# A change to a kernel

A Trainium2 kernel in Tile. Each change is traced through the code before it is run; then its result is given, and at the end why.

## The inputs

From the reference program:

~~~python
D_MODEL = 2048
BATCH = 1
SEQ = 128
DEPTH = 2
DEC_BATCH = 1
DEC_SEQ = 512
PAST_LEN = 128
GRID_W = 64
HEAD_DIM = 128
A_HEADS = 8
A_KV_HEADS = 2
A_WINDOW = 128
A_BLOCK = 128
B_HEADS = 8
NA_ROWS_MAX = 8
NA_COLS = 16
NA_QCOLS = 16
NA_KCOLS = 32
C_HEADS = 8
C_DK = D_MODEL // C_HEADS
C_DV = D_MODEL // C_HEADS
C_CHUNK = 128
Q_BLOCK = 128
ROPE_THETA = 10000.0
EPS = 1e-6
N_EVEN = (DEPTH + 1) // 2
N_ODD = DEPTH // 2
A_Q = A_HEADS * HEAD_DIM
A_KV = A_KV_HEADS * HEAD_DIM
B_W = B_HEADS * HEAD_DIM
EVEN_WIDTH = A_Q + B_W
EVEN_IN = A_Q + 2 * A_KV + 3 * B_W + EVEN_WIDTH
C_WIDTH = C_HEADS * C_DV
ODD_IN = 2 * C_HEADS * C_DK + 2 * C_WIDTH
RPB_R = 2 * NA_ROWS_MAX - 1
RPB_C = 2 * NA_COLS - 1
kernel_name = "hybrid_diffusion_prefix_step"
_drawn_inputs = setup_inputs
def setup_inputs(seed: int = 0) -> dict:
    key = jax.random.key(seed)
    ks = jax.random.split(key, 24)
    f32 = jnp.float32
    nrm = lambda k, shape, s: jax.random.normal(k, shape, f32) * s
    base_dec = jnp.log(-jnp.log1p(-(2.0 ** (-5.0 - jnp.arange(C_HEADS, dtype=f32)))))
    return {
        "x_prompt": nrm(ks[0], (BATCH, SEQ, D_MODEL), 1.0),
        "x_sample": nrm(ks[1], (DEC_BATCH, DEC_SEQ, D_MODEL), 1.0),
        "c": nrm(ks[2], (DEC_BATCH, D_MODEL), 1.0),
        "cache_a_k": nrm(ks[3], (DEC_BATCH, N_EVEN, A_KV_HEADS, PAST_LEN, HEAD_DIM), 1.0),
        "cache_a_v": nrm(ks[4], (DEC_BATCH, N_EVEN, A_KV_HEADS, PAST_LEN, HEAD_DIM), 1.0),
        "cache_b_k": nrm(ks[5], (DEC_BATCH, N_EVEN, B_HEADS, PAST_LEN, HEAD_DIM), 1.0),
        "cache_b_v": nrm(ks[6], (DEC_BATCH, N_EVEN, B_HEADS, PAST_LEN, HEAD_DIM), 1.0),
        "state_ret_f": nrm(ks[7], (DEC_BATCH, N_ODD, C_HEADS, C_DK, C_DV), 0.5),
        "state_ret_b": nrm(ks[8], (DEC_BATCH, N_ODD, C_HEADS, C_DK, C_DV), 0.5),
        "c_ctx": nrm(ks[9], (D_MODEL,), 1.0),
        "w_ada": nrm(ks[10], (DEPTH, D_MODEL, 3 * D_MODEL), 0.5 * D_MODEL ** -0.5),
        "b_ada": nrm(ks[11], (DEPTH, 3 * D_MODEL), 0.01),
        "norm_pre": 1.0 + nrm(ks[12], (DEPTH, D_MODEL), 0.05),
        "norm_post": 1.0 + nrm(ks[13], (DEPTH, D_MODEL), 0.05),
        "w_in_even": nrm(ks[14], (N_EVEN, D_MODEL, EVEN_IN), D_MODEL ** -0.5),
        "w_out_even": nrm(ks[15], (N_EVEN, EVEN_WIDTH, D_MODEL), EVEN_WIDTH ** -0.5),
        "a_sink": nrm(ks[16], (N_EVEN, A_HEADS), 0.5),
        "na_rpb": nrm(ks[17], (N_EVEN, B_HEADS, RPB_R, RPB_C), 0.1),
        "w_in_odd": nrm(ks[18], (N_ODD, D_MODEL, ODD_IN), D_MODEL ** -0.5),
        "w_out_odd": nrm(ks[19], (N_ODD, C_WIDTH, D_MODEL), C_WIDTH ** -0.5),
        "ret_decay_f": base_dec[None] + nrm(ks[20], (N_ODD, C_HEADS), 0.1),
        "ret_decay_b": base_dec[None] + nrm(ks[21], (N_ODD, C_HEADS), 0.1),
        "ret_gn": 1.0 + nrm(ks[22], (N_ODD, C_WIDTH), 0.05),
    }
def setup_inputs(seed=0):
    import zlib
    import numpy as np
    out = dict(_drawn_inputs(seed))
    spreads = {}
    factors = {'a_sink': 8.0, 'na_rpb': 5.885, 'ret_gn': 4.044}
    for name, (base, spread) in spreads.items():
        noise = np.random.default_rng([zlib.crc32(name.encode()), seed]).standard_normal(out[name].shape)
        drawn = base * np.exp(spread * noise) if base else spread * noise
        out[name] = __import__('jax').numpy.asarray(drawn.astype(out[name].dtype))
    for name, factor in factors.items():
        out[name] = (out[name] * factor).astype(out[name].dtype)
    return out
~~~

## The kernel

This version passes the check below. Parts that the changes do not touch are left out, as marked.

~~~python
from collections import deque
from contextlib import ExitStack
import numpy as np
import concourse.bacc as bacc
import concourse.bass as bass
import concourse.tile as tile
from concourse import mybir
from concourse.bass_utils import run_bass_kernel_spmd
F32 = mybir.dt.float32
F32R = mybir.dt.float32r
BF16 = mybir.dt.bfloat16
AF = mybir.ActivationFunctionType
ALU = mybir.AluOpType
PSUM = bass.MemoryType.PSUM
D = 2048
KT = 16
TP = 128
TS = 512
T = TP + TS
GROUPS = ((0, 384), (384, 640))
BOTH = (0, 1)
EPS = 1e-6
SCALE = 128 ** -0.5
NEG = -1e30
# ... lines 25 to 30 stand in the diff
    gates = [n for n in range(16) if n not in FIRST0 and n not in LATE0]
    def gate():
        if gates:
            n = gates.pop(0)
            jobs.append(("W", ("gate", n), 4608 + 128 * n, BOTH))
    jobs = []
    for kv in range(2):
        jobs.append(("W", ("ka", kv), 1024 + 128 * kv, BOTH))
        jobs.append(("W", ("va", kv), 1280 + 128 * kv, BOTH))
# ... lines 40 to 43 left out
    for p in range(4):
        jobs.append(("X", ("vb", p), 3584 + 256 * p, BOTH))
        for h in (2 * p, 2 * p + 1):
            jobs.append(("W", ("kb", h), 2560 + 128 * h, BOTH))
# ... lines 48 to 51 left out
def jobs_out():
    return [("W", ("out", n), 128 * n, (g,)) for g in BOTH for n in range(KT)]
# ... lines 54 to 74 left out
def blocks():
    at, order = {}, []
    for w, kind, _, col, _ in STREAM:
        if (w, kind, col) not in at:
            at[w, kind, col] = len(order)
            order.append((w, kind, col))
    return at, order
# ... lines 82 to 84 left out
class Lane:
    def __init__(self, done, new=1):
        self.q, self.fly, self.done, self.new = deque(), [], done, new
    def add(self, stages, need=()):
        self.q.append((tuple(need), list(stages)))
    def step(self):
        for it in list(self.fly):
            f = it.pop(0)
# ... lines 93 to 96 left out
        for _ in range(self.new):
            if not self.q or any(n not in self.done for n in self.q[0][0]):
                return
            _, stages = self.q.popleft()
            f = stages.pop(0)
# ... lines 102 to 107 left out
def body(tc, io):
    nc = tc.nc
    top = ExitStack()
    top.enter_context(tc.manual_schedule())
    main = top.enter_context(tc.tile_pool(name="main", bufs=1))
    psd = top.enter_context(tc.tile_pool(name="psd", bufs=5, space=PSUM))
    psb = top.enter_context(tc.tile_pool(name="psb", bufs=1, space=PSUM))
    hi = main.tile([128, KT, T], F32R, name="hi")
    lo = main.tile([128, KT, T], F32R, name="lo")
    y = main.tile([128, KT, T], F32, name="y")
    ident = main.tile([128, 128], F32, name="ident")
    ones = main.tile([128, 128], F32, name="ones")
    ones16 = main.tile([128, 1], BF16, name="ones16")
    cols = main.tile([128, 2, 5, KT], F32, name="cols")
    gn = main.tile([128, KT], F32, name="gn")
    sink = main.tile([128, 8], F32, name="sink")
    cvec = main.tile([128, KT, 2], F32, name="cvec")
    mhalf = main.tile([128, 1], F32, name="mhalf")
    sh = [main.tile([128, KT, 2], F32, name=f"sh{l}") for l in range(2)]
    am = [main.tile([128, KT, 2], F32, name=f"am{l}") for l in range(2)]
    gg = [main.tile([128, KT, 2], F32, name=f"gg{l}") for l in range(2)]
# ... lines 129 to 132 left out
    mm = nc.tensor.matmul
    nc.sync.dma_start(y[:, 0:4, :], io["xTp"][:, 0:4, :])
    nc.sync.dma_start(cvec, io["cT"])
    nc.sync.dma_start(cols, io["cols"])
    nc.sync.dma_start(ident, io["ident"])
# ... lines 138 to 140 left out
    def rstd_cols(acc, nt, pool, out, alloc=None):
        ps = alloc() if alloc else bg("T")
        accs = acc if isinstance(acc, list) else [acc]
        for t in range(nt):
            for i, ac in enumerate(accs):
                mm(ps[:, t:t + 1], lhsT=ac[:, 128 * t:128 * t + 128], rhs=ones[:, :1],
                   start=(i == 0), stop=(i == len(accs) - 1))
        v = pool.tile([128, 5], F32, name="msq")
        nc.vector.tensor_scalar(v[:, :nt], ps[:, :nt], 1.0 / D, EPS, op0=ALU.mult, op1=ALU.add)
        nc.gpsimd.tensor_tensor(out[:, :nt], v[:, :nt], mhalf.to_broadcast([128, nt]), op=ALU.pow)
    def rstd_diag(rcol, nt, pool, dg=None):
        if dg is None:
            dg = pool.tile([128, nt, 128], F32, name="rdiag")
        for t in range(nt):
            nc.vector.tensor_scalar(dg[:, t, :], ident, rcol[:, t:t + 1], None, op0=ALU.mult)
        return dg
    def rstd_bc(dg, nt, out, alloc=None):
        for b0 in range(0, nt, 4):
            n = min(4, nt - b0)
            ps = alloc() if alloc else bg("S")
            for t in range(n):
                mm(ps[:, 128 * t:128 * t + 128], lhsT=ones, rhs=dg[:, b0 + t, :], start=True, stop=True)
            nc.scalar.activation(out[:, 128 * b0:128 * (b0 + n)], ps[:, :128 * n], AF.Copy)
    def parts(c0, c1):
        return [(a, b, v) for a, b, v in ((c0, min(c1, TP), 0), (max(c0, TP), c1, 1)) if a < b]
    def unperm(dst, m0, nm):
# ... lines 167 to 173 stand in the diff
        u0 = FIRST_UNIT[BLOCK_AT[w, kind, col]]
        n = UNITS[kind]
        for u in range(n):
            for half in range(2):
# ... lines 178 to 190 stand in the diff
            nc.vector.tensor_tensor(l, r, h.bitcast(F32), op=ALU.subtract)
            halves[s] = (h, l)
# ... lines 193 to 209 stand in the diff
            if u % 8 == 4:
                order.append(("w", u // 8))
        order = deque(order)
        def loads(upto):
            while order and (order[0][0] != "a" or order[0][1] <= upto):
                if order[0][0] == "w" and order[0][1] >= 3 and ("wsplit", order[0][1] - 3) not in done:
                    return
                k, i = order.popleft()
                if k == "a":
                    araw[i] = sraw.tile([128, 1024], F32, name="sraw")
                    nc.sync.dma_start(araw[i], io["ada0"][i])
# ... lines 221 to 239 stand in the diff
            kt, i = divmod(u, 4)
# ... lines 241 to 250 stand in the diff
        h_l, d_l = Lane(done), Lane(done)
        acc = spare[:2]
        def square(kt):
            i = kt % 2
            if kt < 2:
                nc.scalar.activation(acc[i], x[:, kt, :], AF.Square)
            else:
                sq = spare[2 + kt % 3]
                nc.scalar.activation(sq, x[:, kt, :], AF.Square)
                if kt in (8, KT - 4, KT - 2):
                    i = 1
                (nc.vector if i else nc.gpsimd).tensor_tensor(acc[i], acc[i], sq, op=ALU.add)
        rcol = s1.tile([128, 5], F32, name="rcol0")
        rbc = s1.tile([128, T], F32, name="rbc0")
        nst = {}
        def norm_a():
            rstd_cols(acc[0], 5, s1, rcol, dense)
        def norm_b():
            dg = spare[2]
            nst["dg"] = rstd_diag(rcol, 5, s1, dg.rearrange("p (t c) -> p t c", c=128))
        def norm_c():
            rstd_bc(nst["dg"], 5, rbc, dense)
            big, two = [dense() for _ in range(4)], [dense(), bg("O")]
            first_ps.extend([[big[n], two[n // 2][:, 256 * (n % 2):256 * (n % 2) + 256]] for n in range(4)])
            done.add("rbc")
# ... lines 276 to 295 stand in the diff
                done.add(("scaled", kt))
# ... lines 297 to 310 stand in the diff
            def split_x():
                u = x[:, kt, :]
                nc.scalar.activation(hi[:, kt, :], u, AF.Copy)
                nc.vector.tensor_tensor(lo[:, kt, :], u, hi[:, kt, :].bitcast(F32), op=ALU.subtract)
                done.add(("h", kt))
            h_l.add([None, row, turn, mods], [("row", kt)])
            s_l.add([scale_x], ["rbc"] + ([("mods", kt - 1)] if kt > 1 else []))
            w_l.add([split_w], ["rbc", ("w", kt // 2), ("row", kt)] + ([("d", kt - 3)] if kt > 2 else []))
            x_l.add([mod_x, split_x], [("mods", kt), ("scaled", kt)])
            def first_dense(n):
                def f():
                    h, l = wfhl[kt]
                    for p, (wp, xp) in enumerate(((h, hi), (h, lo), (l, hi))):
                        for g, (a, b) in enumerate(GROUPS):
                            mm(first_ps[n][g][:, :b - a], lhsT=wp[:, 128 * n:128 * n + 128], rhs=xp[:, kt, a:b],
                               start=(kt == 0 and p == 0 and (g == 0 or n % 2 == 0)), stop=(kt == KT - 1 and p == 2),
                               skip_group_check=True)
                    if n == 3:
                        wfhl.pop(kt)
                        done.add(("d", kt))
                return f
            d_l.add([None] + [first_dense(n) for n in range(4)], [("h", kt)])
        x_l, s_l, w_l = Lane(done), Lane(done), Lane(done)
        for kt in range(KT):
            queue_h(kt)
        lanes0 = (d_l, s_l, x_l, w_l, h_l)
        def squares(i):
            for kt in range(4 * i, 4 * i + 4):
# ... lines 339 to 357 stand in the diff
            for ln in lanes0:
                ln.step()
        while any(ln.busy() for ln in lanes0):
# ... lines 361 to 374 stand in the diff
    chain = Lane(done)
    adal = Lane(done)
    lanes = [chain, rope, heads, adal]
    ctx = {}
    live = {}
    def step_all():
        for ln in lanes:
            ln.step()
    def room(tag, n, bufs):
        while live.get(tag, 0) + n > bufs:
            assert any(ln.busy() for ln in lanes), tag
            step_all()
        live[tag] = live.get(tag, 0) + n
    def free(tag, n=1):
        live[tag] -= n
    def gate_evac(n, pss, gs, natural, late, pool):
        if late:
            g = pool.tile([128, T], F32, name="qT", bufs=2)
        else:
            g = y[:, n, :]
        for gi in gs:
            ps = pss[gi]
# ... lines 397 to 406 left out
    at = L0.enter_context(tc.tile_pool(name="at", bufs=1))
    AB = {"st": ExitStack()}
    AB["p"] = AB["st"].enter_context(tc.tile_pool(name="at_a", bufs=1))
    cosT = AB["p"].tile([128, TS], F32, name="cosT")
    sinT = AB["p"].tile([128, TS], F32, name="sinT")
    nc.sync.dma_start(cosT, io["cosT"])
    nc.sync.dma_start(sinT, io["sinT"])
    nc.sync.dma_start(sink, io["sink"])
    nc.sync.dma_start(gn, io["gn"])
# ... lines 416 to 431 left out
    def bias_tile(name, src, n):
        if name == ("b", 0):
            AB["st"].close()
            AB["p"] = AB["st"].enter_context(tc.tile_pool(name="at_b", bufs=1))
# ... lines 436 to 438 left out
    def copy_sample(dst, pss, scale=1.0):
        nc.scalar.activation(unperm(dst, 0, 2), perm4(pss[0][:, TP:384]), AF.Copy, scale=scale)
        nc.scalar.activation(unperm(dst, 2, 2), perm4(pss[1][:, :256]), AF.Copy, scale=scale)
    def rope_item(raw, dst, flag):
# ... lines 443 to 446 left out
        def mul():
            nc.vector.tensor_tensor(dst, raw, cosT, op=ALU.mult)
            nc.gpsimd.tensor_tensor(sw, sw, sinT, op=ALU.mult)
# ... lines 450 to 453 left out
    def evac0(role, pss, gs):
# ... lines 455 to 482 left out
        if kind == "va":
# ... lines 484 to 490 left out
            def trs():
# ... lines 492 to 641 left out
        kt = i % KT
# ... lines 643 to 655 left out
    def ada_part(i):
        for v in range(2):
            parts3[i, v] = at.tile([128, 512], BF16, name="adab", bufs=4)
            if i < 2:
                nc.scalar.activation(parts3[i, v], accs[v], AF.Copy)
            else:
                nc.vector.tensor_tensor(parts3[i, v], accs[v], parts3[1, v], op=ALU.subtract)
    def ada_less():
        for v in range(2):
            nc.vector.tensor_tensor(accs[v], accs[v], parts3[0, v], op=ALU.subtract)
    def ada_cols(ids, dst, q4):
        if ids[0] == 0:
            parts3["ps"] = dense()
        ps = parts3["ps"][:, 8 * (ids[0] > 0):]
        for c in range(4):
            for v in range(2):
                for i in ids:
                    mm(ps[:, 2 * c + v:2 * c + v + 1], lhsT=parts3[i, v][:, 128 * c:128 * c + 128], rhs=ones16,
# ... lines 674 to 679 left out
    def ada_fin(l, what, dst):
        for v in range(2):
            d = dst[:, :, v]
            nc.vector.tensor_tensor(d, d, cols[:, l, 2 + what, :], op=ALU.add)
            if what == 1:
                nc.vector.scalar_tensor_tensor(d, d, 1.0, cols[:, l, 0, :], op0=ALU.add, op1=ALU.mult)
            if what == 2:
                nc.vector.tensor_tensor(d, d, cols[:, l, 1, :], op=ALU.mult)
    ada_items = []
    for q, (l, what) in enumerate(((0, 2), (1, 0), (1, 1), (1, 2))):
        dst = {0: sh, 1: am, 2: gg}[what][l]
        for q4 in range(4):
            i0 = KT * (4 * q + q4)
            for n in ADA_UNITS:
                ada_items.append([[lambda i=i0 + j, p=(j == 1 and i0 % KT < 12): ada_unit(i, p) for j in range(n)],
# ... lines 695 to 701 left out
    while i < len(ada_items):
# ... lines 703 to 707 left out
        adal.add([lambda st=st: [f() for f in st] for st in it])
# ... lines 709 to 713 left out
    def evac_out(l, n, pss, gs):
        c = norm_state(l)
        cp = c["pool"]
        for gi in gs:
            a, b = GROUPS[gi]
            w = b - a
            ps = pss[gi]
            if ("acc", gi) not in c:
                c["acc", gi] = cp.tile([128, w], F32, name=f"acc{gi}")
                nc.scalar.activation(c["acc", gi], ps[:, :w], AF.Square)
            else:
                sq = cp.tile([128, 384], F32, name="sq", bufs=2)
                nc.scalar.activation(sq[:, :w], ps[:, :w], AF.Square)
                if n == KT - 1:
                    c["acc", gi] = [c["acc", gi], sq]
                else:
                    nc.gpsimd.tensor_tensor(c["acc", gi], c["acc", gi], sq[:, :w], op=ALU.add)
# ... lines 731 to 737 stand in the diff
    def load_x(l, i):
        if i >= 16:
            return
        c = norm_state(l)
# ... lines 742 to 755 stand in the diff
    def queue_chain(l, gi):
        c = norm_state(l)
        cp = c["pool"]
        a, b = GROUPS[gi]
        w, nt = b - a, (b - a) // 128
        last = l == 1
        dst = io["o_y" if last else "x1"].rearrange("(n p) t -> p n t", p=128)
        st = {}
        def flag(name):
            return lambda: done.add((name, l, gi))
        def n1(acc):
            def f():
                st["rc"] = cp.tile([128, 5], F32, name="rcol", bufs=2)
                rstd_cols(c[acc, gi], nt, cp, st["rc"])
                st["dg"] = rstd_diag(st["rc"], nt, cp)
            return f
        def n2():
            st["rbc"] = cp.tile([128, 384], F32, name="rbc", bufs=2)
            rstd_bc(st["dg"], nt, st["rbc"])
        def res_pair(n):
            v = y[:, n:n + 2, a:b]
            if n == KT - 2:
# ... lines 778 to 780 left out
            def r1():
                for e, i, m in work:
                    e.tensor_tensor(v[:, i:i + m], v[:, i:i + m],
                                    st["rbc"][:, None, :w].to_broadcast([128, m, w]), op=ALU.mult)
# ... lines 785 to 791 left out
        def res(n):
            v = y[:, n, a:b]
            t = {}
            def r1():
                (nc.gpsimd if n % 2 else nc.vector).tensor_tensor(v, v, st["rbc"][:, :w], op=ALU.mult)
            def r2():
                nc.vector.tensor_tensor(v, v, c["x", 8 * gi + n // 2][:, n % 2, :w], op=ALU.add)
            def store():
# ... lines 800 to 811 stand in the diff
                    c["acc2", gi] = cp.tile([128, w], F32, name=f"acc2{gi}")
                    nc.vector.tensor_copy(c["acc2", gi], t["sq"][:, :w])
                elif n == KT - 1:
                    c["acc2", gi] = [c["acc2", gi], t["sq"]]
                    done.add(("acc2", l, gi))
                else:
                    nc.gpsimd.tensor_tensor(c["acc2", gi], c["acc2", gi], t["sq"][:, :w], op=ALU.add)
            return [r1, r2, r3, r4, store]
# ... lines 820 to 826 stand in the diff
                u = t["u"]
                for a2, b2, v in parts(a, b):
                    nc.gpsimd.tensor_scalar(u[:, a2 - a:b2 - a], u[:, a2 - a:b2 - a], am[1][:, n, v:v + 1],
                                            sh[1][:, n, v:v + 1], op0=ALU.mult, op1=ALU.add)
            def h3():
                nc.scalar.activation(hi[:, n, a:b], t["u"][:, :w], AF.Copy)
            def h4():
                nc.vector.tensor_tensor(lo[:, n, a:b], t["u"][:, :w], hi[:, n, a:b].bitcast(F32), op=ALU.subtract)
                if n == KT - 1:
                    done.add(("h1", gi))
            return [h1, h2, h3, h4]
        chain.add([None, n1("acc"), None, n2, flag("rbc")])
        for n in range(0, KT, 2 if last else 1):
# ... lines 840 to 842 left out
        if not last:
            chain.add([None, None, None, n1("acc2"), None, n2, flag("rbc2")], [("acc2", l, gi)])
            for n in range(KT):
                chain.add(hk(n), [("rbc2", l, gi)] if n == 0 else ())
    R = {}
    def open_layer1():
        st = ExitStack()
        R["st"] = st
        R["qkv"] = st.enter_context(tc.tile_pool(name="qkv", bufs=1))
        R["norm"] = ExitStack()
        norm_state(0)["pool"] = R["norm"].enter_context(tc.tile_pool(name="nrm0", bufs=1))
    def open_retention():
        R["norm"].close()
        p = R["pool"] = R["st"].enter_context(tc.tile_pool(name="ret", bufs=1))
        con = p.tile([128, 5, 128], F32, name="rcon")
        nc.sync.dma_start(con, io["rcon"])
        pc = p.tile([128, 2], F32, name="rpc")
        nc.sync.dma_start(pc, io["rpc"])
        dec = p.tile([128, 2, 8], F32, name="dec")
        nc.sync.dma_start(dec, io["dec"])
        lg = p.tile([128, 2, 8], F32, name="lg")
        nc.scalar.activation(lg, dec, AF.Exp)
        nc.vector.tensor_scalar(lg, lg, -1.0, None, op0=ALU.mult)
        kdec = p.tile([128, 2, 8], F32, name="kdec")
        for d in range(2):
            nc.scalar.activation(kdec[:, d, :], lg[:, d, :], AF.Exp, scale=pc[:, d:d + 1])
        cd = p.tile([128, 2, 8], F32, name="cd")
        nc.scalar.activation(cd, lg, AF.Exp, scale=128.0)
        R.update(con=con, lg=lg, kdec=kdec, cd=cd)
# ... lines 872 to 878 stand in the diff
        if kind in ("k", "q"):
            h, d = role[1], role[2]
            t = qkv_tile((kind, h), [128, 2, T], 2 if kind == "k" else 1)
            for gi in gs:
                a, b = GROUPS[gi]
                if gi == 0 or kind == "k":
                    nc.scalar.activation(t[:, d, a:b], pss[gi][:, :b - a], AF.Copy,
                                         scale=1.0 / 16 if kind == "k" else 1.0)
                else:
                    nc.vector.tensor_copy(t[:, d, a:b], pss[gi][:, :b - a])
            if d == 1 and gs[-1] == 1:
                done.add((kind, h))
                if kind == "q" and ("h", h) in R:
# ... lines 892 to 901 stand in the diff
                queue_out(h)
        elif kind == "gate":
            n = role[1]
            for gi in gs:
                a, b = GROUPS[gi]
                chs = [(a + 128 * t, (4, 0, 1, 2, 3)[a // 128 + t]) for t in range((b - a) // 128)]
                if not any(("o", n, ch) in done for _, ch in chs):
                    nc.scalar.activation(y[:, n, a:b], pss[gi][:, :b - a], AF.Silu)
                else:
                    for c0, ch in chs:
                        src = pss[gi][:, c0 - a:c0 - a + 128]
                        if ("o", n, ch) in done:
                            g = R["pool"].tile([128, 128], F32, name="gt", bufs=2)
                            nc.scalar.activation(g, src, AF.Silu)
                            nc.vector.tensor_tensor(y[:, n, c0:c0 + 128], y[:, n, c0:c0 + 128], g, op=ALU.mult)
                        else:
                            nc.scalar.activation(y[:, n, c0:c0 + 128], src, AF.Silu)
                done.update(("g", n, ch) for _, ch in chs)
        else:
            raise ValueError(role)
    def tok(c):
        return slice(0, TP) if c == 4 else slice(TP + 128 * c, TP + 128 * c + 128)
    def queue_states(h):
        c = R["h", h] = {}
        def setup():
            if "pool" not in R:
                open_retention()
# ... lines 929 to 942 stand in the diff
            nc.gpsimd.tensor_tensor(dm, dm, e2, op=ALU.add)
        heads.add([setup], [("k", h), ("v", h)])
        def chunk(ch):
            def trs():
                p = R["pool"]
# ... lines 948 to 990 stand in the diff
        def chunk(ch):
            t = {}
            tk = tok(ch)
            def scores():
                p = R["pool"]
                ps = bg("T")
                q, k = R["q", h], R["k", h]
                for d in range(2):
                    mm(ps[:, :128], lhsT=k[:, d, tk], rhs=q[:, d, tk], start=(d == 0), stop=(d == 1))
# ... lines 1000 to 1007 stand in the diff
                        nc.gpsimd.tensor_tensor(t["q", dr], q[:, :, tk],
                                                c["qd", dr][:, None, :].to_broadcast([128, 2, 128]), op=ALU.mult)
            def outs():
# ... lines 1011 to 1017 stand in the diff
                            mm(o, lhsT=t["q", dr][:, d, :], rhs=S[:, d, :], start=False, stop=(dr == 1 and d == 1))
                if ch == 4:
                    free("v")
                st6 = p.tile([128, 6], F32, name="st6", bufs=2)
                mv = p.tile([128, 4], F32, name="mv", bufs=2)
                nc.vector.bn_stats(st6, o)
# ... lines 1024 to 1033 stand in the diff
                    nc.tensor.transpose(ps[:, 128 * e:128 * e + 128], t["o"][:, 128 * e:128 * e + 128], ident)
                for e in range(2):
                    n = 2 * h + e
                    done.add(("o", n, ch))
                    if ("g", n, ch) not in done:
                        nc.scalar.activation(y[:, n, tk], ps[:, 128 * e:128 * e + 128], AF.Copy, scale=gn[:, n:n + 1])
                    else:
                        nc.vector.scalar_tensor_tensor(y[:, n, tk], ps[:, 128 * e:128 * e + 128], gn[:, n:n + 1],
                                                       y[:, n, tk], op0=ALU.mult, op1=ALU.mult)
            heads.add([scores, outs, fin], [("q", h)] if ch == 0 else ())
        for ch in (0, 1, 2, 3, 4):
            chunk(ch)
    def y_split(k):
        nc.scalar.activation(hi[:, k, :], y[:, k, :], AF.Copy)
        nc.vector.tensor_tensor(lo[:, k, :], y[:, k, :], hi[:, k, :].bitcast(F32), op=ALU.subtract)
# ... lines 1049 to 1051 left out
    for s, sl in enumerate(slots):
# ... lines 1053 to 1057 left out
    pss = None
    def drain(which):
        while any(l.busy() for l in which):
            step_all()
    def X_matmuls(pss, h, l, k0, i, ni, gs):
        for kk in range(2):
            k = k0 + kk
            for p, (xp, wp) in enumerate(((hi, h), (hi, l), (lo, h))):
                for t in range(5):
                    c0 = TP + 128 * t if t < 4 else 0
                    j, o = (t // 2, 256 * (t % 2)) if t < 4 else (2, 0)
                    mm(pss[j][:, o:o + 256], lhsT=xp[:, k, c0:c0 + 128], rhs=wp[:, 256 * kk:256 * kk + 256],
                       start=(i == 0 and kk == 0 and p == 0 and t in (0, 2, 4)),
# ... lines 1071 to 1078 stand in the diff
    ysplit_at = {}
    for base in (end0, end1):
        for i in range(4):
            ysplit_at[base - 3 + i] = range(4 * i, 4 * i + 4)
    s = 0
    while s < NS:
        job, kind, role, gs, unit, half, i, ni, w = slots[s]
        if s == firsts["w_out_even"]:
            drain([rope, heads, adal])
            AB["st"].close()
# ... lines 1089 to 1092 left out
        if s == firsts["w_out_odd"]:
            drain([heads])
            R["st"].close()
            norm1 = ExitStack()
            chain.new = 1
            norm_state(1)["pool"] = norm1.enter_context(tc.tile_pool(name="nrm1", bufs=1))
        if i == 0:
            pss = {}
            if kind == "W":
                for gi in gs:
                    pss[gi] = dense()
            else:
                for j in range(3):
                    pss[j] = dense()
# ... lines 1107 to 1109 left out
        if w == "w_in_odd" and i == 0:
            chain.new = 2
            for gi in gs:
                while ("h1", gi) not in done:
                    step_all()
        h, l = halves.pop(s)
        if kind == "W":
            for kk in range(4):
                k = 4 * i + kk
                for p, (wp, xp) in enumerate(((h, hi), (h, lo), (l, hi))):
                    for gi in gs:
                        a, b = GROUPS[gi]
                        mm(pss[gi][:, :b - a], lhsT=wp[:, 128 * kk:128 * kk + 128], rhs=xp[:, k, a:b],
                           start=(k == 0 and p == 0), stop=(k == KT - 1 and p == 2))
        else:
            X_matmuls(pss, h, l, 2 * i, i, ni, gs)
        if place(s) == 0:
            ahead(s)
        if i == ni - 1:
            if w == "w_in_even":
                evac0(role, pss, gs)
            elif w == "w_in_odd":
                evac1(role, pss, gs)
            else:
                evac_out(0 if w == "w_out_even" else 1, role[1], pss, gs)
        if place(s) == 1:
            ahead(s)
        if s in (end0, end1):
            drain([rope, heads] + ([adal] if s == end0 else []))
# ... lines 1139 to 1143 left out
    top.close()
# ... lines 1145 to 1165 left out
def bias_index():
# ... lines 1167 to 1171 left out
    for b in blk:
# ... lines 1173 to 1176 left out
        m, dm = b
# ... lines 1178 to 1185 left out
def prepare(inp):
# ... lines 1187 to 1219 left out
    W = {n: a[n][0] for n in ("w_in_even", "w_out_even", "w_in_odd", "w_out_odd")}
    wf = W["w_in_even"][:, 4608:4608 + 512].reshape(8, 2, 128, 512).transpose(0, 2, 1, 3)
# ... lines 1222 to 1233 left out
def kernel(**inputs):
    m = prepare(inputs)
    nc = bacc.Bacc("TRN2", target_bir_lowering=False, num_devices=1)
    io = {n: nc.dram_tensor("i_" + n, v.shape, F32, kind="ExternalInput").ap() for n, v in m.items()}
    for n, shp in OUTS.items():
        io[n] = nc.dram_tensor(n, shp, F32, kind="ExternalOutput").ap()
    io["x1"] = nc.dram_tensor("x1_scratch", (D, T), F32, kind="Internal").ap()
# ... lines 1241 to 1249 left out
~~~

## The check

Each version is built for the chip and then run in the instruction-level simulator with its race detector on. The run must end, and the outputs must be finite and agree with the reference within bounds. A version can fail by a data race, a semaphore race, a deadlock, NaN or inf, wrong values, a read of memory that it has not written, or a refusal by the build. The simulator fills memory that was never written with NaN and refuses most reads of bytes that still belong to an earlier tile. Tile gives a tile its slot at its first write; tiles of one tag take their slots in the order in which the code first writes them, while other ready work may be reordered; a deadlock over slots is found when the kernel is built. The race detector takes semaphore waits and drains, with what follows from them, as order. Queue order serves between TensorE's matmuls and transposes, except in the row-tile case below; on another engine it does not order a compute instruction's write after an earlier compute instruction's read, whatever the distance. It also counts as data races, when nothing orders them, two engines on one PSUM bank and 32-partition quadrant, reads included; two matmuls from different row tiles of one tiling mode into one bank and quadrant; and two Pool instructions in which different Q7 cores both read or both write the same 16 partitions, the cores being counted from each operand's start partition. A wait on an engine's compute instruction covers its earlier compute instructions. Most reads of SBUF or PSUM bytes last written under another tensor's name are refused, padding included.

## Change 1, to the kernel above

~~~diff
--- before.py
+++ after.py
@@ -25,6 +25,9 @@
 ADA_UNITS = (1, 2, 2, 2, 1, 2, 2, 2, 2)
 PLACE = {("w_in_even", "W"): 2, ("w_in_even", "X"): 1, ("w_out_even", "W"): 1, ("w_in_odd", "W"): 2,
          ("w_in_odd", "X"): 1, ("w_out_odd", "W"): 0}
+SRAW = 7
+RAW = 5
+LEAD = 2
 LATE0 = (11, 12, 13)
 FIRST0 = (0, 1, 2, 3)
 def jobs_layer0():
@@ -167,7 +170,7 @@
         return dst.rearrange("p (r m c) -> p m r c", r=8, m=4)[:, m0:m0 + nm]
     def perm4(src):
         return src.rearrange("p (m r c) -> p m r c", r=8, c=16)
-    wraw = top.enter_context(tc.tile_pool(name="wraw", bufs=3))
+    wraw = top.enter_context(tc.tile_pool(name="wraw", bufs=RAW))
     whl = top.enter_context(tc.tile_pool(name="whl", bufs=4))
     slots = []
     for job, (w, kind, role, col, gs) in enumerate(STREAM):
@@ -178,13 +181,13 @@
                 slots.append((job, kind, role, gs, u0 + u, half, 2 * u + half, 2 * n, w))
     NS = len(slots)
     raws, halves = {}, {}
-    def load_unit(su):
-        if 2 * su < NS:
-            raws[su] = wraw.tile([128, 1024], F32, name="wraw")
-            nc.sync.dma_start(raws[su], io["wpack"][slots[2 * su][4]])
+    def load_slot(s):
+        if s < NS:
+            raws[s] = wraw.tile([128, 512], F32, name="wraw")
+            nc.sync.dma_start(raws[s], io["wpack"][slots[s][4]][:, 512 * slots[s][5]:512 * slots[s][5] + 512])
     def split_slot(s):
         if s < NS:
-            r = raws[s // 2][:, 512 * (s % 2):512 * (s % 2) + 512]
+            r = raws.pop(s)
             h = whl.tile([128, 512], F32R, name="whi")
             l = whl.tile([128, 512], F32R, name="wlo")
             nc.scalar.activation(h, r, AF.Copy)
@@ -193,17 +196,13 @@
     first_ps = []
     with ExitStack() as st:
         s1 = st.enter_context(tc.tile_pool(name="s1", bufs=1))
-        sraw = st.enter_context(tc.tile_pool(name="sraw", bufs=5))
-        shl = st.enter_context(tc.tile_pool(name="shl", bufs=3))
+        sraw = st.enter_context(tc.tile_pool(name="sraw", bufs=SRAW))
         x = y
         nc.scalar.activation(cvec, cvec, AF.Silu)
-        c4 = s1.tile([128, KT, 4], F32R, name="c4")
-        nc.vector.tensor_copy(c4[:, :, 0:2], cvec)
-        nc.vector.tensor_tensor(c4[:, :, 2:4], cvec, c4[:, :, 0:2].bitcast(F32), op=ALU.subtract)
         bsc1 = s1.tile([128, KT], F32, name="bsc1")
         nc.vector.tensor_scalar_add(bsc1, cols[:, 0, 3, :], 1.0)
         NU = 4 * KT
-        araw, ahl, wf, wfhl = {}, {}, {}, {}
+        araw, wf, wfhl = {}, {}, {}
         order = [("x", 1), ("x", 2), ("x", 3)]
         for u in range(NU):
             order.append(("a", u))
@@ -221,19 +220,10 @@
                 elif k == "x":
                     nc.sync.dma_start(x[:, 4 * i:4 * i + 4, :], io["xTp"][:, 4 * i:4 * i + 4, :])
                 else:
-                    wf[i] = wraw.tile([128, 1024], F32, name="wraw")
+                    wf[i] = s1.tile([128, 1024], F32, name="wf", bufs=3)
                     nc.sync.dma_start(wf[i], io["wfirst"][i])
                     done.add(("w", i))
-        spare = [s1.tile([128, T], F32, name=f"spare{i}") for i in range(3)]
-        spare += [wraw.tile([128, 1024], F32, name="wraw")[:, :T] for _ in range(2)]
-        def a_split(u):
-            if u < NU:
-                h = shl.tile([128, 1024], F32R, name="shi")
-                l = shl.tile([128, 1024], F32R, name="slo")
-                r = araw.pop(u)
-                nc.scalar.activation(h, r, AF.Copy)
-                nc.vector.tensor_tensor(l, r, h.bitcast(F32), op=ALU.subtract)
-                ahl[u] = (h, l)
+        spare = [s1.tile([128, T], F32, name=f"spare{i}") for i in range(5)]
         rowps = {}
         arows = {}
         def a_mm(u):
@@ -241,10 +231,10 @@
             if i == 0:
                 rowps[kt] = bg("ST"[kt % 2])
             ps = rowps[kt]
-            for pi, part in enumerate(ahl.pop(u)):
-                for j in range(4):
-                    mm(ps[:4, :256], lhsT=c4[:, 4 * i + j, :], rhs=part[:, 256 * j:256 * j + 256],
-                       start=(i == 0 and j == 0 and pi == 0), stop=(i == 3 and j == 3 and pi == 1))
+            r = araw.pop(u)
+            for j in range(4):
+                mm(ps[32 * j:32 * j + 2, :256], lhsT=cvec[:, 4 * i + j, :], rhs=r[:, 256 * j:256 * j + 256],
+                   start=(i == 0), stop=(i == 3))
             if i == 3:
                 done.add(("row", kt))
         done = set()
@@ -276,20 +266,19 @@
         def queue_h(kt):
             t = {}
             def row():
-                t["row"] = s1.tile([4, 256], F32, name="adarow", bufs=2)
-                nc.scalar.activation(t["row"], rowps[kt][:4, :256], AF.Copy)
+                t["row"] = r = s1.tile([2, 256], F32, name="adarow", bufs=2)
+                nc.vector.tensor_copy(r, rowps[kt][0:2, :256])
+                for j in range(1, 4):
+                    nc.vector.tensor_tensor(r, r, rowps[kt][32 * j:32 * j + 2, :256], op=ALU.add)
             def turn():
                 for i in range(2):
-                    nc.tensor.transpose(rowps[kt][:, 256 + 4 * i:260 + 4 * i], t["row"][:, 128 * i:128 * i + 128],
-                                        ident[:4, :4])
+                    nc.tensor.transpose(rowps[kt][:, 256 + 2 * i:258 + 2 * i], t["row"][:, 128 * i:128 * i + 128],
+                                        ident[:2, :2])
             def mods():
-                mc = s1.tile([128, 8], F32, name="modc", bufs=2)
-                nc.scalar.activation(mc, rowps.pop(kt)[:, 256:264], AF.Copy)
-                nc.vector.scalar_tensor_tensor(sh[0][:, kt, :], mc[:, 0:2], cols[:, 0, 2, kt:kt + 1], mc[:, 2:4],
-                                               op0=ALU.add, op1=ALU.add)
-                nc.vector.scalar_tensor_tensor(am[0][:, kt, :], mc[:, 4:6], bsc1[:, kt:kt + 1], mc[:, 6:8],
-                                               op0=ALU.add, op1=ALU.add)
-                nc.vector.tensor_scalar(am[0][:, kt, :], am[0][:, kt, :], cols[:, 0, 0, kt:kt + 1], None, op0=ALU.mult)
+                ps = rowps.pop(kt)
+                nc.vector.tensor_scalar(sh[0][:, kt, :], ps[:, 256:258], cols[:, 0, 2, kt:kt + 1], None, op0=ALU.add)
+                nc.vector.tensor_scalar(am[0][:, kt, :], ps[:, 258:260], bsc1[:, kt:kt + 1], cols[:, 0, 0, kt:kt + 1],
+                                        op0=ALU.add, op1=ALU.mult)
                 done.add(("mods", kt))
             def scale_x():
                 nc.gpsimd.tensor_tensor(x[:, kt, :], x[:, kt, :], rbc, op=ALU.mult)
@@ -297,14 +286,14 @@
             def mod_x():
                 u = x[:, kt, :]
                 for a, b, v in parts(0, T):
-                    nc.gpsimd.tensor_scalar(u[:, a:b], u[:, a:b], am[0][:, kt, v:v + 1], sh[0][:, kt, v:v + 1],
+                    nc.vector.tensor_scalar(u[:, a:b], u[:, a:b], am[0][:, kt, v:v + 1], sh[0][:, kt, v:v + 1],
                                             op0=ALU.mult, op1=ALU.add)
             def split_w():
                 r = wf[kt // 2][:, 512 * (kt % 2):512 * (kt % 2) + 512]
                 h = whl.tile([128, 512], F32R, name="whi")
                 l = whl.tile([128, 512], F32R, name="wlo")
                 nc.scalar.activation(h, r, AF.Copy)
-                nc.gpsimd.tensor_tensor(l, r, h.bitcast(F32), op=ALU.subtract)
+                nc.vector.tensor_tensor(l, r, h.bitcast(F32), op=ALU.subtract)
                 wfhl[kt] = (h, l)
                 if kt % 2:
                     done.add(("wsplit", kt // 2))
@@ -339,19 +328,15 @@
                 square(kt)
         def join():
             nc.vector.tensor_tensor(acc[0], acc[0], acc[1], op=ALU.add)
-        loads(4)
+        loads(SRAW - 1)
         for i in range(4):
             squares(i)
         join()
         norm_a()
-        a_split(0)
         norm_b()
-        a_split(1)
-        loads(6)
         main_loads = 0
         for u in range(NU):
-            a_split(u + 2)
-            loads(u + 7)
+            loads(u + SRAW - 1)
             a_mm(u)
             if u == 0:
                 norm_c()
@@ -361,14 +346,16 @@
             for ln in lanes0:
                 ln.step()
             loads(NU)
-            if not order and main_loads < 3 and ("wsplit", 5 + main_loads) in done:
-                load_unit(main_loads)
+            if not order and main_loads < RAW:
+                load_slot(main_loads)
                 main_loads += 1
-        while main_loads < 3:
-            load_unit(main_loads)
+        while main_loads < RAW:
+            load_slot(main_loads)
             main_loads += 1
     for i in range(4):
         split_slot(i)
+        if i < LEAD:
+            load_slot(RAW + i)
     done = set()
     heads = Lane(done)
     rope = Lane(done)
@@ -731,7 +718,7 @@
             for a2, b2, v in parts(a, b):
                 nc.scalar.activation(y[:, n, a2:b2], ps[:, a2 - a:b2 - a], AF.Copy, scale=gg[l][:, n, v:v + 1])
             if n == 4 and gi == 0:
-                for i in range((7, 8)[l]):
+                for i in range((6, 8)[l]):
                     load_x(l, i)
             if n == KT - 1:
                 queue_chain(l, gi)
@@ -742,14 +729,10 @@
         gi, q = divmod(i, 8)
         a, b = GROUPS[gi]
         src = io["x1" if l else "xTn"].rearrange("(n p) t -> p n t", p=128)
-        if l == 0 and i < 4:
-            tag = "kkqv"[i]
+        if l == 0 and i < 3:
+            tag = "kkq"[i]
             room(tag, 1, 2 if tag == "k" else 1)
-            if tag == "v":
-                t = R["qkv"].tile([128, 5, 256], F32, name="v1", bufs=1)[:, :3, :].rearrange("p n t -> p (n t)")
-                c["x", i] = t.rearrange("p (n t) -> p n t", n=2)
-            else:
-                c["x", i] = R["qkv"].tile([128, 2, T], F32, name=tag + "1", bufs=2 if tag == "k" else 1)[:, :, :384]
+            c["x", i] = R["qkv"].tile([128, 2, T], F32, name=tag + "1", bufs=2 if tag == "k" else 1)[:, :, :384]
         else:
             c["x", i] = c["pool"].tile([128, 2, 384], F32, name="xres", bufs=(3, 8)[l])
         nc.sync.dma_start(c["x", i][:, :, :b - a], src[:, 2 * q:2 * q + 2, a:b])
@@ -800,12 +783,12 @@
                 if n % 2:
                     nc.sync.dma_start(dst[:, n - 1:n + 1, a:b], y[:, n - 1:n + 1, a:b])
                     i = 8 * gi + n // 2
-                    if i < 4:
-                        free("kkqv"[i])
+                    if i < 3:
+                        free("kkq"[i])
                     else:
                         load_x(l, i + 3)
             def r3():
-                t["sq"] = cp.tile([128, 384], F32, name="sq2", bufs=4)
+                t["sq"] = cp.tile([128, 384], F32, name="sq2", bufs=3)
                 nc.scalar.activation(t["sq"][:, :w], v, AF.Square)
             def r4():
                 if n == 0:
@@ -820,7 +803,7 @@
         def hk(n):
             t = {}
             def h1():
-                t["u"] = cp.tile([128, 384], F32, name="u", bufs=6)
+                t["u"] = cp.tile([128, 384], F32, name="u", bufs=5)
                 nc.vector.tensor_tensor(
                     t["u"][:, :w], y[:, n, a:b], st["rbc"][:, :w], op=ALU.mult)
             def h2():
@@ -872,7 +855,7 @@
     def qkv_tile(key, shape, bufs):
         if key not in R:
             room(key[0], 1, bufs)
-            R[key] = R["qkv"].tile(shape, F32, name=key[0] + "1", bufs=bufs)
+            R[key] = R["qkv"].tile(shape, F32R if key[0] == "v" else F32, name=key[0] + "1", bufs=bufs)
         return R[key]
     def evac1(role, pss, gs):
         kind = role[0]
@@ -892,10 +875,12 @@
                     queue_out(h)
         elif kind == "v":
             h = role[1]
-            v = qkv_tile(("v", h), [128, 5, 256], 1)
-            for j in range(2):
-                nc.scalar.activation(v[:, 2 * j:2 * j + 2, :], pss[j].rearrange("p (b d) -> p b d", b=2), AF.Copy)
-            nc.vector.tensor_copy(v[:, 4, :], pss[2][:, :256])
+            v = qkv_tile(("v", h), [128, 2, 5, 256], 1)
+            for j in range(3):
+                b = slice(2 * j, min(2 * j + 2, 5))
+                ps = pss[j].rearrange("p (b d) -> p b d", b=2)[:, :b.stop - b.start]
+                nc.scalar.activation(v[:, 0, b, :], ps, AF.Copy)
+                nc.vector.tensor_tensor(v[:, 1, b, :], ps, v[:, 0, b, :].bitcast(F32), op=ALU.subtract)
             done.add(("v", h))
             queue_states(h)
             if ("q", h) in done:
@@ -929,14 +914,14 @@
             p, con, lg = R["pool"], R["con"], R["lg"]
             c["Sb", 3] = p.tile([128, 2, 256], F32, name="Sb", bufs=4)
             nc.sync.dma_start(c["Sb", 3], io["st_b"][h].rearrange("(a p) e -> p a e", p=128))
-            c["Sf", 0] = p.tile([128, 2, 256], F32, name="Sf", bufs=2)
+            c["Sf", 0] = p.tile([128, 2, 256], F32, name="Sf", bufs=4)
             nc.sync.dma_start(c["Sf", 0], io["st_f"][h].rearrange("(a p) e -> p a e", p=128))
-            dm = c["D"] = p.tile([128, 128], F32, name="Dm", bufs=2)
-            e2 = p.tile([128, 128], F32, name="De", bufs=2)
+            dm = c["D"] = p.tile([128, 128], F32, name="Dm", bufs=1)
+            e2 = p.tile([128, 128], F32, name="sT")
             nc.scalar.activation(dm, con[:, 0, :], AF.Exp, scale=lg[:, 0, h:h + 1])
             nc.scalar.activation(e2, con[:, 0, :], AF.Exp, scale=lg[:, 1, h:h + 1])
             for d in range(2):
-                c["qd", d] = p.tile([128, 128], F32, name=f"qd{d}", bufs=2)
+                c["qd", d] = p.tile([128, 128], F32, name=f"qd{d}", bufs=1)
                 nc.scalar.activation(c["qd", d], con[:, 3 + d, :], AF.Exp, scale=lg[:, d, h:h + 1])
             nc.gpsimd.tensor_tensor(dm, dm, con[:, 1, :], op=ALU.mult)
             nc.gpsimd.tensor_tensor(e2, e2, con[:, 2, :], op=ALU.mult)
@@ -948,43 +933,56 @@
                 ps = bg("T")
                 for d in range(2):
                     nc.tensor.transpose(ps[:, 128 * d:128 * d + 128], R["k", h][:, d, tok(ch)], ident)
-                if ch != 3:
-                    c["kf", ch] = p.tile([128, 256], F32, name="kf", bufs=4)
-                    nc.scalar.activation(c["kf", ch], ps[:, :256], AF.Copy, scale=R["kdec"][:, 0, h:h + 1])
-                if ch != 0:
-                    c["kb", ch] = p.tile([128, 256], F32, name="kb", bufs=2)
-                    nc.vector.tensor_scalar(c["kb", ch], ps[:, :256], R["kdec"][:, 1, h:h + 1], None, op0=ALU.mult)
+                for d, key in enumerate(("kf", "kb")):
+                    if ch != (3, 0)[d]:
+                        t = c[key] = p.tile([128, 2, 256], F32R, name=key)
+                        nc.scalar.activation(t[:, 0, :], ps[:, :256], AF.Copy, scale=R["kdec"][:, d, h:h + 1])
+                        nc.vector.scalar_tensor_tensor(t[:, 1, :], ps[:, :256], R["kdec"][:, d, h:h + 1],
+                                                       t[:, 0, :].bitcast(F32), op0=ALU.mult, op1=ALU.subtract)
             def kv(key):
                 ps = bg("S")
+                k, v = c[key], R["v", h]
                 for d in range(2):
-                    mm(ps[:, 256 * d:256 * d + 256], lhsT=c[key, ch][:, 128 * d:128 * d + 128],
-                       rhs=R["v", h][:, ch, :], start=True, stop=True)
+                    for i, (kp, vp) in enumerate(((0, 0), (0, 1), (1, 0))):
+                        mm(ps[:, 256 * d:256 * d + 256], lhsT=k[:, kp, 128 * d:128 * d + 128], rhs=v[:, vp, ch, :],
+                           start=(i == 0), stop=(i == 2))
                 return ps.rearrange("p (a e) -> p a e", a=2)
             def back():
                 s = kv("kb")
                 p = R["pool"]
                 if ch == 4:
-                    o = p.tile([128, 2, 256], F32, name="So", bufs=2)
-                    nc.scalar.activation(o, s, AF.Copy)
-                    c["ob"] = o
+                    c["o"] = p.tile([128, 2, 256], F32, name="So")
+                    nc.scalar.activation(c["o"], s, AF.Copy)
                 else:
                     n = c["Sb", ch - 1] = p.tile([128, 2, 256], F32, name="Sb", bufs=4)
                     nc.vector.scalar_tensor_tensor(n, c["Sb", ch], R["cd"][:, 1, h:h + 1], s, op0=ALU.mult, op1=ALU.add)
-            def pfwd():
-                s = kv("kf")
-                o = R["pool"].tile([128, 2, 256], F32, name="So", bufs=2)
-                nc.vector.tensor_copy(o, s)
-                c["of"] = o
-                nc.sync.dma_start(io["o_rb"][h].rearrange("(a p) e -> p a e", p=128), c["ob"])
-            def pst():
-                nc.sync.dma_start(io["o_rf"][h].rearrange("(a p) e -> p a e", p=128), c["of"])
+            def back_out():
+                nc.sync.dma_start(io["o_rb"][h].rearrange("(a p) e -> p a e", p=128), c["o"])
             def fwd():
                 s = kv("kf")
-                n = c["Sf", ch + 1] = R["pool"].tile([128, 2, 256], F32, name="Sf", bufs=2)
-                nc.vector.scalar_tensor_tensor(n, c["Sf", ch], R["cd"][:, 0, h:h + 1], s, op0=ALU.mult, op1=ALU.add)
-            c["fwd", ch] = fwd
-            heads.add([trs] + ([] if ch == 0 else [back]) + ([pfwd, pst] if ch == 4 else []))
-        for ch in (3, 2, 1, 0, 4):
+                p = R["pool"]
+                if ch == 4:
+                    c["o"] = p.tile([128, 2, 256], F32, name="So")
+                    nc.vector.tensor_copy(c["o"], s)
+                    return
+                n = c["Sf", ch + 1] = p.tile([128, 2, 256], F32, name="Sf", bufs=4)
+                if ch > 0:
+                    nc.scalar.activation(n, s, AF.Copy)
+                    return
+                nc.vector.scalar_tensor_tensor(n, c["Sf", 0], R["cd"][:, 0, h:h + 1], s, op0=ALU.mult, op1=ALU.add)
+                for i in (2, 3):
+                    nc.vector.scalar_tensor_tensor(c["Sf", i], c["Sf", i - 1], R["cd"][:, 0, h:h + 1], c["Sf", i],
+                                                   op0=ALU.mult, op1=ALU.add)
+            def fwd_out():
+                nc.sync.dma_start(io["o_rf"][h].rearrange("(a p) e -> p a e", p=128), c["o"])
+            if ch == 4:
+                heads.add([trs, back, back_out, None, fwd, fwd_out])
+                heads.add([None])
+                heads.add([None])
+            else:
+                heads.add([trs] + [back] * (ch > 0) + [fwd] * (ch < 3))
+            heads.add([None])
+        for ch in (4, 3, 2, 1, 0):
             chunk(ch)
     def queue_out(h):
         c = R["h", h]
@@ -1000,8 +998,11 @@
                 if ch == 4:
                     free("q")
                     free("k")
-                t["s"] = p.tile([128, 128], F32, name="sT", bufs=2)
-                nc.vector.tensor_tensor(t["s"], ps[:, :128], c["D"], op=ALU.mult)
+                sf = p.tile([128, 128], F32, name="sT")
+                t["s"] = p.tile([128, 2, 128], F32R, name="sS")
+                nc.vector.tensor_tensor(sf, ps[:, :128], c["D"], op=ALU.mult)
+                nc.scalar.activation(t["s"][:, 0, :], sf, AF.Copy)
+                nc.vector.tensor_tensor(t["s"][:, 1, :], sf, t["s"][:, 0, :].bitcast(F32), op=ALU.subtract)
                 if ch != 4:
                     for dr in range(2):
                         t["q", dr] = p.tile([128, 2, 128], F32, name=f"qs{dr}", bufs=2)
@@ -1011,7 +1012,8 @@
                 p = R["pool"]
                 ps = bg("O")
                 o = ps[:, :256]
-                mm(o, lhsT=t["s"], rhs=R["v", h][:, ch, :], start=True, stop=(ch == 4))
+                for i, (sp, vp) in enumerate(((0, 0), (0, 1), (1, 0))):
+                    mm(o, lhsT=t["s"][:, sp, :], rhs=R["v", h][:, vp, ch, :], start=(i == 0), stop=(ch == 4 and i == 2))
                 if ch != 4:
                     for dr, S in ((0, c["Sf", ch]), (1, c["Sb", ch])):
                         for d in range(2):
@@ -1024,10 +1026,8 @@
                 nc.vector.bn_aggr(mv[:, 0:2], st6)
                 nc.vector.tensor_scalar_add(mv[:, 2:3], mv[:, 1:2], EPS)
                 nc.gpsimd.tensor_tensor(mv[:, 3:4], mv[:, 2:3], mhalf, op=ALU.pow)
-                t["o"] = p.tile([128, 256], F32, name="on", bufs=2)
+                t["o"] = p.tile([128, 256], F32, name="on")
                 nc.vector.tensor_scalar(t["o"], o, mv[:, 0:1], mv[:, 3:4], op0=ALU.subtract, op1=ALU.mult)
-                if ch < 3:
-                    c["fwd", ch]()
             def fin():
                 ps = bg("T")
                 for e in range(2):
@@ -1071,8 +1071,7 @@
                        stop=(i == ni - 1 and kk == 1 and p == 2), skip_group_check=True)
     def ahead(s):
         split_slot(s + 4)
-        if s % 2 == 0:
-            load_unit((s + 6) // 2)
+        load_slot(s + LEAD + RAW)
     def place(s):
         w, kind = slots[s][8], slots[s][1]
         return PLACE[w, kind]
~~~

### Trace

1. The hunks in order.
 - Constants SRAW 7, RAW 5, LEAD 2.
 - `wraw`: three 1024-column units become five 512-column slots; `load_unit` becomes `load_slot`.
 - Stage 0: `c4`, `shl` and `a_split` go; `wf` and two of the five `spare` tiles move to `s1`.
 - `a_mm`: four plain F32 products at partitions 32*j of banks "S"/"T".
 - `row`/`turn`/`mods`: sums of two rows, two-column transposes, reads of PSUM columns 256:260.
 - `mod_x` and `split_w` move to VectorE; the load loop uses the new counts.
 - Residual loads: tags "kkq", six at first; `sq2` goes from 4 to 3, `u` from 6 to 5.
 - `v`: high and low F32R parts.
 - Retention: `Sf` 4, `Dm`, `qd`, `So`, `kf`, `kb`, `sT`, `on` 1 each, new `sS`; chunk order 4,3,2,1,0; forward states move out of `outs`.
 - `ahead`: loads slot s + 7.

2. Weight slots. Loads 0..4 fill five slots; splits 0 and 1 precede loads 5 and 6. `ahead(0)` splits 4 and loads 7, whose slot was slot 2's, split earlier. In general load s+7 reuses the slot of s+2, split at s-2. The column range uses `slots[s][5]`, which is `half`. This closes.

3. Stage 0 loads. `loads(6)` fetches units 0..6, seven tiles. Before `a_mm(u)`, `loads(u + 6)` takes the slot of u-1, already read. `w` 3 comes after unit 28, asked for at u=22; it needs split 0, whose row 1 is done at u=7. The load order does not starve.

4. `a_mm`. Does `start=(i == 0)` for each j clear another group's bits? The outputs start at 0, 32, 64 and 96 with M=2. The Trainium skill's PSUM page says clearing goes by bank and written quadrant, so the four groups are independent. All use 128 contraction rows, hence one row tile; different column tiles may share a bank. Each group adds at i=0..3, before `turn` touches the bank.

5. `row`: each `tensor_tensor` has one PSUM input and one SBUF input, a legal mix. `mods` reads 256:258 and 258:260, exactly what the two transposes write. Row kt is done at u=4kt+3 and `mods` runs at 4kt+6; bank reuse starts at 4kt+8. This closes.

6. Space. Stage 0 drops: 7680+24576+20480+12288+256 becomes 12800+12288+28672+10240 bytes, small tiles aside. With `ret` open: `v` +5120, `wraw` -2048; `Sf` +4096, `Dm` -512, `De` -1024, `qd` -1024, `kf` -2048, `kb` 0, `So` -2048, `sT` -512, `sS` +1024, `on` -1024. The ret part is -3072, so the total changes by 0. With `nrm0`: +5120-2048-1536-1536 = 0. Space closes.

7. Residuals. Indices 0..2 use k,k,q and 3..5 use three `xres`. The store of index 3 loads 6, after index 3's `r2`. The store for i=15 asks for 18 and returns. `v1` is now allocated only with its new shape and F32R.

8. `v` evacuation: j=2 gives `b = slice(4,5)` and one 256-column block. Low minus high is formed after the ACT write it reads. `kv` and the first products of `outs` have F32R on both operands.

9. Retention lane. Chunk 4 starts at step 0: `back` 1, `back_out` 2, `fwd` 4, `fwd_out` 5. Three Nones follow, so chunk 3 starts at step 4, after the older item's `fwd`. Chunk 2 starts at 6 with `fwd` at 8, chunk 1's `trs` follows at 8; chunk 0 starts at 10 with `fwd` at 11. The key `c["kf"]` is therefore read before it is replaced. Sf[3] and Sf[2] hold raw products, then the loop at ch=0 applies Sf[1], Sf[2], Sf[3] in the right order. `outs` of chunk 0 comes later. `on` and `sS` each have their reader in the older item, which runs first. The next head's `v` waits for `free("v")` in `outs` 4, so `Sf`, `Sb`, `Dm` and `qd` have been read by then.

10. `sq2` with 3. With two starts per step, two `r4` precede two `r3`, so two are live, plus at most a kept last one. This closes.

11. `u` with 5. How many are live? `hk` is [h1, h2, h3, h4], and `h4` on VectorE is the last reader. `chain` starts with new=1, but `if w == "w_in_odd" and i == 0: chain.new = 2` precedes `while ("h1", gi) not in done: step_all()`. `jobs_out` ends with g=1, n=15, where `queue_chain(0, 1)` is called, so the printed code runs group 1's `hk` items after that setting.

12. Steps for group 1: pairs (0,1), (2,3), (4,5), (6,7) start at steps 0,1,2,3. At step 2, h1 of 4 makes five live tiles: 0..4. Then h1 of 5 writes a sixth. Its slot is tile 0's. Tile 0 has had h1 and h2 earlier and h3 in this step; its `h4` is issued at step 3. The old count of six fitted exactly.

13. Can tile 0's `h4` go first? It is not dependent on tile 5, but it is a VectorE instruction that the code issues after h1 of 5, also on VectorE. Under `tc.manual_schedule()` the issue order appears to be the code's. The other rings fit that: old `shl` held exactly three and `sraw` exactly five. In that order h1 of 5 waits for an instruction behind it on its own queue. The lane lines 93-96 and 102-107 are left out, but the printed lines already give two starts and one stage per item per step. Only reordering by the scheduler would save it.

14. Weighing. The column-tiled `a_mm`, the F32R states and the slot counts close. The remaining fault is the `u` ring, five slots for six live tiles, met on every run if code order holds. The build is expected to find a cycle over slots in group 1's second normalisation, step 2.

Verdict before the run: it deadlocks (chance of passing: 27 in 100).

### Result

The version deadlocked.

~~~text
DeadlockException: Deadlock detected!
Tile u_14524 (needed by I-14525, InstTensorTensor from kernel.py::807) is waiting for a slot of tag 'u' (without tag= or offset=, a tile's tag is its name) of pool 'nrm0' (bufs=5); all of that tag's slots are held by u_14472, u_14474, u_14496, u_14498, u_14522.
Tile wraw_14588 (needed by I-14589, InstDMACopy from kernel.py::187) is waiting for a slot of tag 'wraw' (without tag= or offset=, a tile's tag is its name) of pool 'wraw' (bufs=5); all of that tag's slots are held by wraw_14455, wraw_14480, wraw_14504, wraw_14530, wraw_14558.
If the tiles on a line above must be live at the same time, raise bufs= for their tag or give some of them another tag.
  line 1240, in kernel: with tile.TileContext(nc) as tc:
~~~

## Trying a fix

Steps 11 to 13 found it. Tag `u` of `nrm0` has bufs=5, and its five holders are the live tiles counted there; u_14524 is the sixth, at line 807's `h1`. The `wraw` wait is likely a consequence: its splits queue behind that stalled VectorE instruction.

~~~diff
--- before.py
+++ after.py
@@ -814,9 +814,8 @@
             def h3():
                 nc.scalar.activation(hi[:, n, a:b], t["u"][:, :w], AF.Copy)
-            def h4():
                 nc.vector.tensor_tensor(lo[:, n, a:b], t["u"][:, :w], hi[:, n, a:b].bitcast(F32), op=ALU.subtract)
                 if n == KT - 1:
                     done.add(("h1", gi))
-            return [h1, h2, h3, h4]
+            return [h1, h2, h3]
         chain.add([None, n1("acc"), None, n2, flag("rbc")])
         for n in range(0, KT, 2 if last else 1):
~~~

`h3` now holds both the high copy and the low subtraction, so a tile's last reader is issued two steps after `h1`, before that step starts new items. Two starts per step leave at most four live tiles, and five slots suffice without the 1536 bytes of a sixth. VectorE may wait for ScalarE there, but only on earlier work. A race or wrong values in the retention rewrite could still have been hidden. Chance of passing: 77 in 100.

The patched version passed the check.

The pass confirms that five slots serve `hk` once `h3` also holds the low subtraction, and that the `wraw` wait was a consequence. The patched version was not run on a chip. The patch cures the fault for the check and keeps `bufs=5`. It gives up the stage between the ScalarE copy and the VectorE subtraction that reads it. A sixth slot for `u` would also serve the count, but it needs 1536 more bytes per partition.

## Why change 1 failed

A tile takes its slot at its first write, as the check's description says, and that write waits until the last reader of the slot's earlier tile is done. Under `tc.manual_schedule()`, the stall follows when that reader stands behind the waiting write on the same engine. Before the change the ring held as many tiles as the lane kept live, so each last reader was issued ahead of the write that reused its slot.

On a chip. The build stops while the instructions are being ordered, so no program exists and nothing reaches a chip.

The trace in hindsight. Steps 11 to 13 decided it.

Step 8 misnames one operation: the code subtracts the high part from the PSUM value, and the difference is the low part.

Steps 9, 10, 12 and 13, and the patch's count of four live tiles, rested on the left-out lane lines for details of the stepping; 13 also inferred the issue order under `manual_schedule`. The first result settles that doubt: no reordering saved it.

To carry over. When a ring's `bufs` is cut in a staged lane, count the live tiles at the lane's highest start rate, here two per step, and check whether the last reader of the oldest tile is issued after the next first write, on the same engine or behind work that depends on that write.
